# A change to a kernel

A Trainium2 kernel in raw Bass. Each change is traced through the code before it is run; then its result is given, and at the end why.

## The inputs

From the reference program:

~~~python
D_MODEL = 1024
BATCH = 1
SEQ = 1024
DEPTH = 1
CHUNK = 64
HEAD_DIM = 64
PLE_DIM = 256
EPS = 1e-6
A_HEADS = 8
A_KV_HEADS = 2
A_GROUP = A_HEADS // A_KV_HEADS
A_WINDOW = 128
A_BAND_CHUNKS = A_WINDOW // CHUNK
A_WIDTH = A_HEADS * HEAD_DIM
A_QKV = (A_HEADS + 2 * A_KV_HEADS) * HEAD_DIM
B_HEADS = 16
B_HEAD_DIM = 64
B_WIDTH = B_HEADS * B_HEAD_DIM
B_GROUPS = 2
B_STATE = 128
B_CONV = 4
B_XBC = B_WIDTH + 2 * B_GROUPS * B_STATE
B_IN = B_WIDTH + B_XBC + B_HEADS
C_HEADS = 8
C_WIDTH = C_HEADS * HEAD_DIM
C_LEFT_CHUNKS = 8
C_BAND_CHUNKS = C_LEFT_CHUNKS + 1
C_REL_FUTURE = CHUNK - 1
C_REL_PAST = 256
C_REL_SIZE = C_REL_FUTURE + C_REL_PAST + 1
C_QKV = 3 * C_WIDTH
MIX_WIDTH = A_WIDTH + B_WIDTH + C_WIDTH
IN_WIDTH = A_QKV + B_IN + C_QKV
PEER_HEADS = 8
PEER_KEYS = 128
PEER_EXPERTS = PEER_KEYS * PEER_KEYS
PEER_KEY_DIM = 256
PEER_TOPK = 16
PEER_TOKEN_BLOCK = 128
kernel_name = "hybrid_stream_swa_ssd_chunkrel_peer"
~~~

The reference program's inputs, by name, type and shape:

~~~text
x: float32 [1, 1024, 1024]
p: float32 [1, 1, 1024, 256]
mix_norm: float32 [1, 1024]
w_in: float32 [1, 1024, 4880]
a_q_norm: float32 [1, 64]
a_k_norm: float32 [1, 64]
a_sinks: float32 [1, 8]
a_out_norm: float32 [1, 512]
b_conv_w: float32 [1, 4, 1536]
b_conv_b: float32 [1, 1536]
b_dt_bias: float32 [1, 16]
b_a_log: float32 [1, 16]
b_d: float32 [1, 16]
b_out_norm: float32 [1, 1024]
c_q_norm: float32 [1, 64]
c_k_norm: float32 [1, 64]
c_rel_bias: float32 [1, 8, 320]
c_out_norm: float32 [1, 512]
w_out: float32 [1, 2048, 1024]
ffn_norm: float32 [1, 1024]
peer_w_query: float32 [1, 1024, 2048]
peer_sub_keys: float32 [1, 8, 2, 128, 128]
peer_u: float32 [1, 16384, 1024]
peer_v: float32 [1, 16384, 1024]
ple_norm: float32 [1, 1024]
ple_w_gate: float32 [1, 1024, 1024]
ple_w_proj: float32 [1, 256, 1024]
~~~

## The kernel

This version passes the check below. Parts that the changes do not touch are left out, as marked.

~~~python
from contextlib import ExitStack
import numpy as np
import concourse.bass as bass
from concourse import mybir
F32 = mybir.dt.float32
U32 = mybir.dt.uint32
ALU = mybir.AluOpType
ACT = mybir.ActivationFunctionType
AX = mybir.AxisListType
P = 128
SEQ, D = 1024, 1024
TILES = SEQ // P
# ... lines 13 to 30 left out
PH, PK, PKD, TOPK = 8, 128, 256, 16
KK = PH * TOPK
GT = 2
GROUPS = TILES // GT
# ... lines 35 to 43 left out
PART = 2 * TOPK
SEG_PARTS = 4
PARTS = KK // PART
BEHIND = PART + LAG
SLOTS = SEQ + BEHIND
LAST = TILES - 1
QUERY_UNITS = 4
# ... lines 51 to 63 left out
def blend(*lists):
    at = [((i + 0.5) / len(steps), n, i) for n, steps in enumerate(lists) for i in range(len(steps))]
# ... lines 66 to 68 left out
def tiles_of(g):
    return range(g * GT, g * GT + GT)
def c_items(g, half):
    return [(half * 4 + i, t) for i in range(4) for t in tiles_of(g)]
# ... lines 73 to 82 left out
def a_steps(g):
    pairs = [(t, p) for t in tiles_of(g) for p in range(A_PAIRS)]
# ... lines 85 to 87 left out
            out.append(("a_s", *pairs[i + 2]))
        if p == A_PAIRS - 1:
            out.append(("a_e", t))
        out.append(("a_v", t, p))
        if p == A_PAIRS - 1:
            out.append(("a_o", t))
        if i + 1 < len(pairs):
            out.append(("a_t", *pairs[i + 1]))
    return out
def project(g, unit):
    return [("p", g, unit, half) for half in range(2)]
def projected_steps(g):
    turn = lambda kind: [("c_turn", t, kind) for t in tiles_of(g)]
    (aq0, aq1), (ck0, ck1), (cq0, cq1), (cv0, cv1) = (project(g, unit) for unit in PROJECTED)
    sums = lambda unit: ("p_sum", g, unit)
    norm = lambda kind: ("hnorm", g, kind)
    if g:
        return ([("p", g, "akv", 1), aq0, sums("akv"), aq1, ck0, sums("aq"), ("root", g, "a"), ck1, norm("a"), sums("ck"), ("root", g, "ck"), cq0]
                + [("a_k", g)] + [("a_turn", t) for t in tiles_of(g)] + [norm("ck"), cq1] + turn("ck")
                + [cv0, sums("cq"), ("root", g, "cq"), cv1, norm("cq")])
    return ([("p", g, "akv", 1), aq0, sums("akv"), aq1, ck0, sums("aq"), ("root", g, "a"), norm("a"), ck1] + [("a_k", g)]
            + [("a_turn", t) for t in tiles_of(g)] + [sums("ck"), ("root", g, "ck"), norm("ck"), cq0, cq1] + turn("ck")
            + [cv0, sums("cq"), ("root", g, "cq"), norm("cq"), cv1] + turn("cq"))
def c_steps(g):
    out = []
    for half in range(2):
        items, units = c_items(g, half), c_units(g, half)
        ahead = 3
        out += [("c_s", g, half, n) for n in range(ahead)]
        for u, parts in enumerate(units):
            out.append(("c_u", g, half, u))
            for n, k in parts:
                if k == items[n][1] and ahead < len(items):
                    out.append(("c_s", g, half, ahead))
                    ahead += 1
            if u:
                out.append(("c_v", g, half, u - 1))
        out += [("c_v", g, half, len(units) - 1), ("c_o", g, half)]
    return out
def x_steps(g):
    between = {0: [("dt_soft", g)], 1: [("dt_end", g)], 3: [("cs", g)]} if g else {1: [("cs", g)]}
    out = [("dt", g)] if g else [("dt", g), ("dt_soft", g), ("dt_end", g)]
    for c in range(XCH):
        out.append(("x", g, c))
        out += between.get(c, [])
        if c:
            out.append(("x_conv", g, c - 1))
    return out + [("x_conv", g, XCH - 1)]
def scan_steps(t):
    halves = lambda kind: [(kind, t, c) for c in range(B_GROUPS)]
    sums = [("b_seg", t)] if t < GT else [("b_seg", t, i) for i in range(SEG_PARTS)]
    return sums + halves("b_turn") + [("b_cb", t)] + halves("b_off") + halves("b_diag") + halves("b_state")
def o_order(g):
    if g:
        return [(c, part) for c in range(2) for part in range(4)]
    return [(c, first + i) for first in (0, 2) for c in range(2) for i in range(2)]
def o_steps(g):
    if g == 0:
# ... lines 146 to 162 stand in the diff
    out = [] if g else [("n1", g), ("n1_r", g)]
    out += [("n1_t", t, half) for t in tiles_of(g) for half in range(2)]
    a = a_steps(g)
    if g:
        a = a[:3] + [("c_turn", t, "cq") for t in tiles_of(g)] + a[3:]
    out += projected_steps(g) + blend(a, x_steps(g))
    silu, bias = [("x_silu", g)], [("c_bias", g, 0), ("c_bias", g, 1)]
    c, o = c_steps(g), o_steps(g)
    z = [("zh", g, u, half) for u in range(2) for half in range(2)] if g else [("z", t, u) for u in range(2) for t in tiles_of(g)]
    first, second = (scan_steps(t) for t in tiles_of(g))
    gates = [("z_gate", t) for t in tiles_of(g)]
    turned = [[("y_t", "b", t, half) for half in range(2)] for t in tiles_of(g)]
    mixed = [("y_t", which, t, 0) for which in "ac" for t in tiles_of(g)]
    if g == 0:
        beside = blend([[step] for step in c[2:]], [silu + z[1:2], first[:1] + z[2:3]])
        out += bias + c[:2] + z[:1] + [step for steps in beside for step in steps] + [("y_n", g)] + z[3:] + mixed
        out += first[1:4] + second[:1] + first[4:6] + o[:1] + first[6:] + [("z_silu", g)] + gates[:1]
        out += second[1:4] + [("b_n", 0, 1)] + second[4:6] + o[1:2] + second[6:] + gates[1:] + [("b_n", 1, 1)]
# ... lines 181 to 189 stand in the diff
def turned_norm(t):
    return [("n2_t", t, half) for half in range(2)]
def first_tile():
    first, first_keys = query_of(0, 0)
    second, second_keys = query_of(0, 1)
    tops = [[("top", k, i) for i in range(6)] for k in range(2)]
    out = [("y_t", "b", 1, half) for half in range(2)] + own_o(1, (1, 0)) + turned_norm(0)
    out += first + [("un", 0)] + first_keys + tops[0] + [("g_exp", 0)] + tops[1] + [("g_norm", 0)]
    out += own_o(1, (1, 1), (0, 2)) + second[:1] + own_o(1, (0, 3)) + second[1:]
    return out + second_keys[:1] + own_o(1, (1, 2)) + second_keys[1:] + [("g_exp", 1)]
def second_tile():
    first, first_keys = query_of(1, 0)
    second, second_keys = query_of(1, 1)
    return [own_o(1, (1, 3)), [("n2", 1, 1)] + turned_norm(1) + first, first_keys[:1] + second[:1] + first_keys[1:],
            second[1:], second_keys]
def through_hbm(t):
    return t >= GT and t % GT > 0
def norm_no(t):
    return t if t < GT else GT - 1 + t // GT
PACE = dict(n1=0.2, n1_r=0.2, n1_t=1.2, p=4.7, a_k=0.7, a_turn=1.2, c_turn=1.2, a_s=0.9, a_t=1.2, a_v=0.9, c_s=1.2, c_u=1.2, c_v=0.9, x=3.7,
            dt=1.8, cs=0.4, z=4.7, zh=4.7, y_n=9.0, b_seg=1.4, b_turn=1.2, b_cb=1.0, b_off=4.0, b_diag=3.5, b_state=0.6, y_t=1.2, b_n=12.0, o=4.7, n2=4.0, o1=1.8, p1=1.8,
            n2_t=1.2, q_t=1.2, q_s=1.2)
def slot_steps(n):
    t, h, s = n // KK, n // TOPK % PH, n % TOPK
    out = [("slot", n)]
    k = n // TOPK + 2
    if 2 <= k < TILES * PH and 2 <= s <= 12 and s % 2 == 0:
        out.append(("top", k, s // 2 - 1))
    if 2 <= k - 1 < TILES * PH and s == 1:
        out.append(("g_exp", k - 1))
    if 2 <= k - 1 < TILES * PH and s == 6:
        out.append(("g_norm", k - 1))
    if n == 1:
        out.append(("g_norm", 1))
    if t < LAST and h == 6 and s == 8 and through_hbm(t + 1):
        out.append(("un_in", t + 1))
    if n < SEQ and n % PART == PART - 1:
# ... lines 227 to 233 stand in the diff
        out.append(("add", done // P))
    row = n + 3 - BEHIND
    if 0 <= row < SEQ and row % (EDGE * Q) == 0:
        out.append(("spread", row // (EDGE * Q)))
    return out
def gate_steps(t):
    return [("g_in", t), ("g_root", t), ("g_p", t), ("g_t", t, 0), ("g_t", t, 1), ("g_mm", t, 0), ("g_mm", t, 1), ("g_sig", t),
            ("g_ple", t, 0), ("g_ple", t, 1), ("g_out", t)]
def needs_sum(step):
    return step[0] not in ("g_in", "g_p", "g_ple")
def last_steps():
    return [("add", LAST)] + [step for step in gate_steps(LAST) if needs_sum(step)]
FRONT_SPANS = [(26, 229), (229, 481), (481, 733)]
GATE_AT = [740 + 38 * t for t in range(LAST)]
def slot_time(n):
    full = BEHIND
    return 1.3 * min(n, full) + 2.6 * max(0, n - full)
def before_slots():
    return front_steps(0) + first_tile()
def beside_slots():
    todo = {}
    def put(n, step):
        todo.setdefault(n, []).append(step)
    late = query_steps(0, [2, 3])
    for n, steps in enumerate(second_tile()):
        for step in steps:
            put(n, step)
    for i, step in enumerate(late):
        put(18 + 8 * i // len(late), step)
    for g, (begin, end) in zip(range(1, GROUPS), FRONT_SPANS):
        steps = front_steps(g) + query_steps(g, range(QUERY_UNITS))
        cost = np.cumsum([PACE.get(st[0], 0.2) for st in steps])
        n, first, last = begin, slot_time(begin), slot_time(end)
        for step, c in zip(steps, cost):
            while n < end - 1 and slot_time(n + 1) < first + (last - first) * c / cost[-1]:
                n += 1
            put(n, step)
    put(FRONT_SPANS[-1][1], ("g_load",))
    for m in range(TILES * PARTS):
        put(m * PART + 25, ("rows", m))
        put(m * PART + PART + 6, ("w_turn", m))
    for t, n in enumerate(GATE_AT):
        for i, step in enumerate(gate_steps(t)):
            put(n + (4 if n < SEQ else 6) * i, step)
    for i, step in enumerate(step for step in gate_steps(LAST) if not needs_sum(step)):
        put(SLOTS - 24 + 4 * i, step)
    return todo
def whole_program(later):
    out, todo = before_slots(), beside_slots()
    for n in range(SLOTS):
        out += slot_steps(n) + todo.get(n - later, [])
    return out + last_steps()
def by_scalar(kind, t):
    return t < LAST if kind == "g_t" else t >= GT
def v_rows(n):
    early = BEHIND - RV
    if early <= n < BEHIND:
# ... lines 291 to 295 left out
class BankPlan:
# ... lines 297 to 299 left out
    def take(self, key, pool, width, copies, counted=True, hold=False):
# ... lines 301 to 310 left out
        for b in place:
            self.last[b] = (name, begin + copies)
            self.used[b] = self.turn
            if hold:
# ... lines 315 to 319 left out
def plan_banks():
# ... lines 321 to 329 left out
    for n, step in order:
        kind, *at = step
        vacated = vacated or step == ("n1", 1) or kind == "p1"
        pool = range(4) if n >= 25 else range(6) if vacated else range(8)
        if kind == "p1":
            t, u, half = at
            if half == 0:
                plan.take(("p", t // GT, f"q{u}", t % GT), pool, 1, 1, hold=True)
            else:
                plan.release(("p", t // GT, f"q{u}", t % GT))
        elif kind == "p":
            g, unit, half = at
            for lt in range(GT):
                if half == 0 or unit == "akv":
                    plan.take(("p", g, unit, lt), pool, 1, copies_of.get(unit, 1), hold=True)
# ... lines 345 to 347 left out
        elif kind == "zh":
            g, u, half = at
            for t in tiles_of(g):
                if half == 0:
                    plan.take(("z", t, u), pool, 1, 1, hold=True)
            for t in tiles_of(g):
                if half:
                    plan.release(("z", t, u))
        elif kind == "o1":
            t, c, part = at
            if part == 0:
                plan.take(("o", t // GT, c, t % GT), range(4), 1, 1, hold=True)
            elif part == 3:
                plan.release(("o", t // GT, c, t % GT))
        elif kind == "o":
            g, c, part = at
            for lt in range(GT):
                if part == 0:
                    plan.take(("o", g, c, lt), pool if g else range(4), 1, 1, hold=True)
# ... lines 367 to 369 left out
        elif kind in ("a_s", "c_s"):
# ... lines 371 to 375 left out
        elif kind == "a_v" and at[1] == 0:
            plan.take(("a_out", at[0]), pool, 1, 1, counted=False, hold=True)
        elif kind == "a_o":
            plan.release(("a_out", at[0]))
        elif kind == "c_v" and at[2] == 0:
            plan.take(("c_out", at[0], at[1]), pool, 1, GT, counted=False, hold=True)
        elif kind == "c_o":
            plan.release(("c_out", at[0], at[1]))
        elif kind in ("g_mm", "g_ple") and at[1] == 0:
            plan.take((kind, at[0]), pool, 2, 1, hold=(kind == "g_ple" and at[0] == LAST))
        elif kind in singles:
# ... lines 387 to 397 left out
def ordinals(program, *kinds):
    return {step: n for n, step in enumerate(st for st in program if st[0] in kinds)}
class Trunk:
    def __init__(self, nc, ctx, io):
# ... lines 402 to 407 left out
        self.sq_no = {at: n for n, at in enumerate((g, unit, lt) for g in range(GROUPS) for unit in ("akv", "aq", "ck", "cq") for lt in range(GT))}
        self.pv_no = ordinals(program, "a_v", "c_v")
        self.root_no = ordinals(program, "root")
        self.half_no = {st: n for n, st in enumerate(st for st in program if (st[0] == "p" and st[3] == 0) or (st[0] in ("p1", "o1") and frees_block(*st)) or (st[0] == "o" and st[3] < 3) or (st[0] == "zh" and st[3] == 0))}
# ... lines 412 to 433 left out
        self.front = sb("front", [P, 26118])
# ... lines 435 to 492 left out
        self.head_row = in_yT(0, REL_SIZE)[0:C_HEADS]
        self.ext = in_yT(320, C_NEAR + P)[0:C_HEADS]
        self.neg = in_yT(1216, 512)
        self.wg = cut(0, 8192).rearrange("p (c n) -> p c n", n=D)
        self.wp = cut(8192, 2048).rearrange("p (c n) -> p c n", n=D)
        self.fT = cut(14336, 1024).rearrange("p (c n) -> p c n", n=P)
        self.gate = cut(15360, 1024)
        self.g_square = cut(16384, 1024)
        self.hg = cut(17408, 2048).rearrange("p (b n) -> p b n", n=D)
        self.p_tok = cut(19456, PLE)
        self.p_T = cut(19712, PLE).rearrange("p (c n) -> p c n", n=P)
        self.v_more = cut(19968, MORE_V * D).rearrange("p (b n) -> p b n", n=D)
        self.u_more = [cut(10240 + b * D, D) for b in range(MORE_U)]
        self.kept = [cut(19968 + (MORE_V + b) * D, D) for b in range(KEPT)]
        self.z_early = self.v_ring[:, 4:4 + GT, :]
        self.z_late = cut(18432, 2048).rearrange("p (t n) -> p t n", n=B_WIDTH)
        self.seg_early = [self.v_ring[:, 2 * t:2 * t + 2, :] for t in range(GT)]
        self.rs = sb("rs", [P, TILES])
        self.spread = sb("spread", [P, 32 + 2 * EDGE * Q * 32])
        self.wT = sb("wT", [P, PART])
        self.scores = sb("scores", [P, 2, PH, 2 * PK])
        self.top = sb("top", [P, 2, TOPK])
        self.top_i = sb("top_i", [P, 2, TOPK], U32)
        self.top_f = sb("top_f", [P, 2, TOPK])
        self.best = sb("best", [P, TOPK])
        self.best_i = sb("best_i", [P, TOPK], U32)
        self.pair_i = sb("pair_i", [P, 2, TOPK], U32)
        self.pair_f = sb("pair_f", [P, 2 * TOPK])
        self.hot = sb("hot", [P, 2 * TOPK, TOPK])
        self.cand = self.hot[:, 0:TOPK, :]
        self.halves = sb("halves", [P, 2, TOPK])
        self.steps16 = sb("steps16", [P, TOPK])
        self.row_f = sb("row_f", [P, 2, KK])
        self.idx_u = sb("idx_u", [P, 2, KK], U32)
        self.idx_v = sb("idx_v", [P, 2, PART], U32)
        self.gates = sb("gates", [P, 2, KK])
        self.negbest = sb("negbest", [P, 1])
        self.gexp = sb("gexp", [P, TOPK])
        self.gsum = sb("gsum", [P, 1])
        self.dots = sb("dots", [P, 2, KK])
        self.weights = sb("weights", [P, KK])
        self.g_ms = sb("g_ms", [P, 2])
        self.stream = dram("stream", (SEQ, D))
        self.after = dram("after", (SEQ, D))
        self.cs_rows = dram("cs_rows", (GT * B_HEADS, P))
        self.ext_rows = dram("ext_rows", (C_HEADS, C_NEAR + P))
        self.skew = dram("skew", (C_HEADS, P * (C_NEAR + P)))
        self.c_bias_all = dram("c_bias_all", (P, C_HEADS * C_NEAR))
        self.weights_in = io["weight_blocks"]
        self.o_chunks = [0, 12, 4, 8]
        in_ring = [u for u in range(GROUPS * UNITS) if u not in KEPT_BLOCKS]
        self.turn_of = {u: n for n, u in enumerate(in_ring)}
        self.in_ring = in_ring
        pieces = lambda ap: ap.rearrange("p b n -> p (b n)").rearrange("p (c n) -> p c n", n=UNIT)
        homes = [self.scores[:, 1]] + [self.v_ring[:, at:at + 2, :] for at in (6, 0, 2, 4)]
        self.kept_block = {u: pieces(home) for u, home in zip(KEPT_BLOCKS, homes)}
        self.block_end = {}
        for g in range(GROUPS):
            t = g * GT + GT - 1
            ends = ([("p", g, "akv", 1)] + [("p", g, unit, half) for unit in PROJECTED for half in range(2)]
                    + [("x", g, 2 * j + 1) for j in range(6)] + [("zh", g, u, half) if g else ("z", t, u) for u in range(2) for half in range(2)]
                    + o_steps(g) + own_o(t)
                    + [("p1", t, u, half) if u < (1 if g else 2) else ("p", g, f"q{u}", half) for u in range(QUERY_UNITS) for half in range(2)])
            for i, step in enumerate(ends):
                if g * UNITS + i in self.turn_of:
                    self.block_end.setdefault(step, []).append(self.turn_of[g * UNITS + i])
        sem = lambda name: ctx.enter_context(nc.semaphore(name))
        used = sorted({b.place for b in self.bank.values()})
        self.filled = {p: sem(f"filled_{p}") for p in used}
        self.copied = {p: sem(f"copied_{p}") for p in used}
        self.w_in = [sem(f"w{b}_in") for b in range(RW)]
        self.kept_in = {u: sem(f"kept_block{u}_in") for u in KEPT_BLOCKS}
        self.x_here = [sem(f"x{b}_in") for b in range(2)]
        self.bias_in = [sem(f"c_bias{b}_in") for b in range(2)]
        self.u_in = [sem(f"u{b}_in") for b in range(RU + MORE_U)]
        self.v_in = [sem(f"v{b}_in") for b in range(RV + MORE_V)]
        self.hg_in = [sem(f"hg{b}_in") for b in range(2)]
        self.h_in = [sem(f"h{b}_in") for b in range(2)]
        (self.consts_in, self.row_in, self.tile_here, self.tile_held, self.h_out, self.scores_taken, self.consts_made, self.a_dist, self.ext_made,
         self.ext_out, self.skew_out, self.skew_cut, self.far_made, self.a_bias_full, self.sub_here, self.rows_ready,
         self.qk_ready, self.sink_turned, self.zeroed, self.steps_made, self.row_gain_in, self.act_link, self.dve_link, self.w_free, self.n1_root,
         self.n1_rs, self.xn_full, self.sq_sum, self.rooted, self.hn_full, self.a_p_full, self.se_full, self.se_exp,
         self.pv_done, self.c_p_full, self.yn_root, self.yn_rs, self.yn_full, self.bn_root, self.bn_rs, self.bn_full,
         self.raw_full, self.conv_full, self.silu_full, self.dt_soft, self.dt_exp, self.dt_done, self.dtA_full, self.tables_full,
         self.cs_out, self.seg0_in, self.seg1_in, self.seg_exp, self.seg_rel, self.m_full, self.xend_full, self.off_added, self.state_full,
         self.z_full, self.gated, self.n2_root, self.n2_rs, self.un_full, self.un_kept,
         self.idx_full, self.best_full, self.gexp_full, self.gates_full, self.u_free, self.v_free, self.gelu_full, self.weights_full,
         self.spread_full, self.sum_full, self.after_out, self.wg_in, self.p_in, self.g_root, self.g_rs, self.g_done,
         self.stored) = (sem(name) for name in (
            "consts_in row_in tile_here tile_held h_out scores_taken consts_made a_dist ext_made "
            "ext_out skew_out skew_cut far_made a_bias_full sub_here rows_ready "
            "qk_ready sink_turned zeroed steps_made row_gain_in act_link dve_link w_free n1_root "
            "n1_rs xn_full sq_sum rooted hn_full a_p_full se_full se_exp "
            "pv_done c_p_full yn_root yn_rs yn_full bn_root bn_rs bn_full "
            "raw_full conv_full silu_full dt_soft dt_exp dt_done dtA_full tables_full "
            "cs_out seg0_in seg1_in seg_exp seg_rel m_full xend_full off_added state_full "
            "z_full gated n2_root n2_rs un_full un_kept "
            "idx_full best_full gexp_full gates_full u_free v_free gelu_full weights_full "
            "spread_full sum_full after_out wg_in p_in g_root g_rs g_done "
            "stored").split())
    def const_parts(self):
        at, parts = 0, []
        for n in CONSTS.values():
            parts.append(self.consts[:, at:at + n])
            at += n
        return parts
    def u_slot(self, n):
        if n < GROW_U:
            return self.u_ring[:, n % RU, :], self.u_in[n % RU], n // RU * 16 + 16
        turn, slot = divmod(n - GROW_U, RU + MORE_U)
        if slot < MORE_U:
            return self.u_more[slot], self.u_in[RU + slot], turn * 16 + 16
        return self.u_ring[:, slot - MORE_U, :], self.u_in[slot - MORE_U], (GROW_U // RU + turn) * 16 + 16
    def h_of(self, t):
        return self.tile_io[:, t, :] if t < GT else self.h[:, t % GT, :]
    def sum_of(self, t):
        return self.kept[t - LAST + KEPT] if LAST - KEPT <= t < LAST else self.hg[:, t % 2, :]
    def c_logits_of(self, no):
        return self.third_logits if no % 3 == 2 else self.c_logits[:, no % 3, :]
    def z_of(self, g):
        return self.z_late if g else self.z_early
    def seg_of(self, t):
        return self.seg_early[t].rearrange("p b (h l) -> p (b h) l", l=P) if t < GT else self.seg
# ... lines 616 to 620 left out
    def block_src(self, u):
        g, i = divmod(u, UNITS)
        if U_O <= i < U_Q:
            c, part = o_order(g)[i - U_O]
# ... lines 625 to 633 left out
def sync_program(nc, sp, k, io):
# ... lines 635 to 644 left out
    def load_block(turn):
        u = k.in_ring[turn]
        if turn >= RW:
# ... lines 648 to 652 left out
            elif end[0] == "o1":
# ... lines 654 to 694 left out
        for lt in range(GT):
# ... lines 696 to 699 left out
    def keep_tiles(g):
        for t in filter(through_hbm, tiles_of(g)):
            sp.wait_ge(k.un_full, t + 1)
            sp.dma_start(rows(k.stream, t), k.h_of(t)).then_inc(k.h_out, 16)
        if g + 1 < GROUPS:
            for lt in range(GT):
                filled(("o", g, 1, lt))
            for t in tiles_of(g + 1):
# ... lines 708 to 719 left out
    def gate_weights():
        for lt in range(GT):
            filled(("q_s", LAST - GT + 1 + lt, QUERY_UNITS - 1))
# ... lines 723 to 742 left out
    for step in whole_program(LATER["SP"]):
# ... lines 744 to 782 left out
        elif kind == "n2" and (at[0] + at[1]) % GT == 0:
# ... lines 784 to 799 left out
def gpsimd_program(nc, pool, k, io):
# ... lines 801 to 817 left out
    def front_gone():
        pool.wait_ge(k.tile_held, GROUPS - 1)
        pool.wait_ge(k.h_out, 16 * (GROUPS - 1))
        for lt in range(GT):
            b = k.bank["q_s", LAST - GT + 1 + lt, QUERY_UNITS - 1]
# ... lines 823 to 836 left out
    def gather_v(n):
        m, r = divmod(n, PART)
        column = r % Q * (PART // Q) + r // Q
# ... lines 840 to 849 left out
    for kind, *at in whole_program(0):
        if kind == "slot":
            if at[0] < SEQ:
# ... lines 853 to 855 left out
def scalar_program(nc, act, k):
# ... lines 857 to 867 left out
    def n1(g):
# ... lines 869 to 873 left out
        for lt in range(GT):
# ... lines 875 to 879 left out
        for lt in range(GT):
# ... lines 881 to 894 left out
    def project(g, unit, half):
        if half == 0:
            return
        for lt, t in enumerate(tiles_of(g)):
# ... lines 899 to 921 left out
        at, n = dict(a=(0, 20), ck=(20, 16), cq=(36, 16))[kind]
# ... lines 923 to 925 left out
    def a_k(g):
# ... lines 927 to 929 left out
        for lt, t in enumerate(tiles_of(g)):
# ... lines 931 to 933 left out
        lt = t % GT
# ... lines 935 to 937 left out
        lt = t % GT
# ... lines 939 to 942 left out
        o, lt = t * A_PAIRS + p, t % GT
# ... lines 944 to 954 left out
        part = k.a_sink[:, t % GT, :]
        act_fn(part, part, ACT.Exp, scale=-1.0).then_inc(k.se_exp, 1)
    def c_s(g, half, n):
        i, t = c_items(g, half)[n]
        o, lt = (g * 2 + half) * 8 + n, t % GT
        copied(("c_s", g, half, n))
        part = k.c_logits_of(o)[:, 0:len(c_keys(t)) * P]
        act_fn(part, part, ACT.Exp, bias=k.c_neg[:, lt, i:i + 1], scale=-1.0, accum_out=k.c_sum[:, lt, i:i + 1]).then_inc(k.c_p_full, 1)
# ... lines 963 to 1000 left out
    def y_n(g):
# ... lines 1002 to 1005 left out
        parts = [y[:, lt, :] for y in (k.y_a, k.y_c) for lt in range(GT)]
        for i, part in enumerate(parts):
# ... lines 1008 to 1010 left out
        for i, part in enumerate(parts):
            act_fn(part, part, ACT.Copy, scale=k.ms[:, 2 + i:3 + i]).then_inc(k.yn_full, 1)
    def b_seg_part(t, i):
        g, lt = divmod(t, GT)
# ... lines 1015 to 1030 left out
        lt, seg = t % GT, k.seg_of(t)
# ... lines 1032 to 1054 left out
    def z_silu(g):
        for t in tiles_of(g):
# ... lines 1057 to 1063 left out
        at = 6 + t % GT
# ... lines 1065 to 1072 left out
    def n2(t, n):
        g = t // GT
        for lt in range(t % GT, t % GT + n):
# ... lines 1076 to 1079 left out
    def hold(t):
# ... lines 1081 to 1085 left out
        lt = t % GT
# ... lines 1087 to 1100 left out
    def gelu(m):
        act.wait_ge(k.u_free, (m + 1) * PART)
        part = k.dots[:, m // PARTS % 2, m % PARTS * PART:(m % PARTS + 1) * PART]
        act_fn(part, part, ACT.Gelu).then_inc(k.gelu_full, 1)
    def w_turn(m):
        _, ps, copied_ = filled(("w_turn", m))
        act_fn(k.wT[:], ps[:, 0:PART], ACT.Copy).then_inc(copied_, 1)
    def rows_of_values(m):
        _, ps, copied_ = filled(("rows", m))
        if m >= 2:
            _, here, count = k.v_slot((m - 1) * PART - 1)
            act.wait_ge(here, count)
        act_fn(k.idx_v[:, m % 2, :], ps[:, 0:PART], ACT.Copy).then_inc(copied_, 1)
# ... lines 1114 to 1121 left out
        at = dict(a=0, b=4 + 4 * half, c=12)[which]
# ... lines 1123 to 1127 left out
    def spread_weights(b):
        copied(("w_turn", b * EDGE * Q // PART))
# ... lines 1130 to 1133 left out
        for s in range(Q):
            own = slice(s * PART, (s + 1) * PART)
# ... lines 1136 to 1163 left out
    for step in whole_program(LATER["ACT"]):
        kind, *at = step
        if kind == "n1":
            n1(*at)
        elif kind == "n1_r":
# ... lines 1169 to 1202 left out
        elif kind == "zh":
            g, u, half = at
            if half:
                for t in tiles_of(g):
# ... lines 1207 to 1221 left out
        elif kind == "n2":
            n2(*at)
        elif kind == "n2_t":
            n2_t(*at)
        elif kind == "hold":
            hold(*at)
# ... lines 1228 to 1253 left out
def vector_program(nc, dve, k):
# ... lines 1255 to 1296 left out
        lt = t % GT
# ... lines 1298 to 1300 left out
        for lt in range(GT):
# ... lines 1302 to 1308 left out
        at, n = dict(a=(0, 20), ck=(20, 16), cq=(36, 16))[kind]
        chain.link(nc.vector.reciprocal(k.hm[:, at:at + n], k.hm[:, at:at + n]))
        for lt in range(GT):
# ... lines 1312 to 1325 left out
        o, (g, lt) = t * A_PAIRS + p, divmod(t, GT)
# ... lines 1327 to 1338 left out
        lt = t % GT
# ... lines 1340 to 1343 left out
        lt = t % GT
# ... lines 1345 to 1362 left out
        o, lt, n = (g * 2 + half) * 8 + no, t % GT, len(c_keys(t)) * P
# ... lines 1364 to 1373 left out
        for lt in range(GT):
# ... lines 1375 to 1406 left out
        n = GT * B_HEADS
        dve.wait_ge(copied_, b.begin + (3 if g else 4))
        tt(k.to_end[:], ps[:, 2 * P:2 * P + n], k.cs[:], ALU.subtract).then_inc(copied_, 1)
    def of_heads(table, t, c):
        at = t % GT * B_HEADS + c * 8
        return spread_heads(table[:, at:at + 8], 8)
    def b_turn(t, c):
        _, ps, copied_ = filled(("b_turn", t, c))
        cols = slice(c * B_HALF, (c + 1) * B_HALF)
        tt(heads(k.xdt[:, cols]), heads(ps), of_heads(k.dt, t, c), ALU.mult).then_inc(copied_, 1)
        if t < GT:
            tt(heads(k.y_b[:, t % GT, cols]), heads(ps), spread_heads(k.rows[:, 2, c * 8:c * 8 + 8], 8), ALU.mult).then_inc(copied_, 1)
    def b_cb(t):
        _, ps, copied_ = filled(("b_cb", t))
        tt(heads(k.cbm, P), heads(ps[:, 2 * P:4 * P], P), k.tri[:].unsqueeze(1).broadcast_to([P, B_GROUPS, P]), ALU.mult).then_inc(copied_, 1)
    def b_off(t, c):
        g, o = t // GT, t * B_GROUPS + c
        b, ps, copied_ = filled(("b_off", t, c))
        if c == 0:
            dve.wait_ge(k.tables_full, g + 1)
        cols = slice(c * B_HALF, (c + 1) * B_HALF)
        if t < GT:
            tt(heads(k.xend[:, cols]), heads(ps), of_heads(k.from_start, t, c), ALU.mult).then_inc(copied_, 1)
        tt(heads(k.state[:, cols]), heads(k.state[:, cols]), of_heads(k.whole, t, c), ALU.mult).then_inc(k.state_full, 1)
        if c == 0:
            dve.wait_ge(k.seg_exp, t + 1)
            copied(("b_cb", t))
        part = k.seg_of(t)[:, c * 8:c * 8 + 8, :]
        tt(part, part, k.cbm[:, c * P:(c + 1) * P].unsqueeze(1).broadcast_to([P, 8, P]), ALU.mult).then_inc(k.m_full, 1)
        dve.wait_ge(copied_, b.done)
        copied(("b_turn", t, c))
        y = k.y_b[:, t % GT, cols]
        tt(y, y, k.xend[:, cols], ALU.add).then_inc(k.off_added, 1)
        dve.wait_ge(k.off_added, o + 1)
        tt(heads(k.xend[:, cols]), heads(k.xdt[:, cols]), of_heads(k.to_end, t, c), ALU.mult).then_inc(k.xend_full, 1)
    def b_diag(t, c):
        _, ps, copied_ = filled(("b_diag", t, c))
        y = k.y_b[:, t % GT, c * B_HALF:(c + 1) * B_HALF]
        tt(y, ps, y, ALU.add).then_inc(copied_, 1)
    def b_state(t, c):
        _, ps, copied_ = filled(("b_state", t, c))
        dve.wait_ge(k.state_full, t * B_GROUPS + c + 1)
        part = k.state[:, c * B_HALF:(c + 1) * B_HALF]
        tt(part, ps, part, ALU.add).then_inc(copied_, 1)
    def z_gate(t):
        dve.wait_ge(k.z_full, t // GT + 1)
        for c in range(B_GROUPS):
            copied(("b_diag", t, c))
        y = k.y_b[:, t % GT, :]
        tt(y, y, k.z_of(t // GT)[:, t % GT, :], ALU.mult).then_inc(k.gated, 1)
    def y_t(which, t, half):
        _, ps, copied_ = filled(("y_t", which, t, half))
        lt = t % GT
        at = dict(a=0, b=4 + 4 * half, c=12)[which]
        tt(k.yT[:, at:at + 4, lt * P:(lt + 1) * P], ps.rearrange("p (c n) -> p c n", n=P),
           k.out_gain[:, at:at + 4].unsqueeze(2).broadcast_to([P, 4, P]), ALU.mult).then_inc(copied_, 1)
    def o_half(g, c, lt):
        _, ps, copied_ = filled(("o", g, c, lt))
# ... lines 1465 to 1477 stand in the diff
            dve.wait_ge(k.row_gain_in, 16)
        inverse(k.n2_root, t + 1, k.rs[:, t:t + n], k.n2_rs)
        dve.wait_ge(k.n2_rs, t + 1)
        for lt in range(t % GT, t % GT + n):
            stt(k.un[:, lt, :], k.h_of(g * GT + lt), k.rs[:, g * GT + lt:g * GT + lt + 1], k.gain_row[:], ALU.mult, ALU.mult).then_inc(k.un_full, 1)
    def sixteen_best(vals, idx, src, scratch):
        chain.link(nc.vector.max(vals[:, 0:8], src))
        chain.link(nc.vector.max_index(idx[:, 0:8], vals[:, 0:8], src))
        chain.link(nc.vector.match_replace(scratch, vals[:, 0:8], src, -3e38))
        chain.link(nc.vector.max(vals[:, 8:16], scratch))
        return nc.vector.max_index(idx[:, 8:16], vals[:, 8:16], scratch)
    def top(kk, step):
        if step < 2:
            t, head = divmod(kk, PH)
            if step == 0:
                copied(("q_s", t, head // 2))
            part = k.scores[:, t % 2, head, step * PK:(step + 1) * PK]
            last = sixteen_best(k.top[:, step, :], k.top_i[:, step, :], part, part)
            if step:
                last.then_inc(k.scores_taken, 1)
            else:
                chain.link(last)
        elif step == 2:
            dve.wait_ge(k.scores_taken, kk + 1)
            chain.link(nc.vector.tensor_copy(k.top_f[:], k.top_i[:]))
            chain.link(tt(k.cand, k.top[:, 0, :].unsqueeze(2).broadcast_to([P, TOPK, TOPK]),
                          k.top[:, 1:2, :].broadcast_to([P, TOPK, TOPK]), ALU.add))
        elif step == 3:
            if kk:
                dve.wait_ge(k.gexp_full, kk)
            flat = k.cand.rearrange("p a b -> p (a b)")
            chain.link(sixteen_best(k.best[:], k.best_i[:], flat, flat))
        elif step == 4:
            if kk == 0:
                dve.wait_ge(k.steps_made, 1)
            chain.link(ts(k.pair_i[:, 0, :], k.best_i[:], 4, None, ALU.logical_shift_right))
            chain.link(ts(k.pair_i[:, 1, :], k.best_i[:], 15, None, ALU.bitwise_and))
            chain.link(nc.vector.tensor_copy(k.pair_f[:], k.pair_i[:].rearrange("p a b -> p (a b)")))
            chain.link(tt(k.hot[:], k.pair_f[:].unsqueeze(2).broadcast_to([P, 2 * TOPK, TOPK]),
                          k.steps16[:].unsqueeze(1).broadcast_to([P, 2 * TOPK, TOPK]), ALU.is_equal))
            by_side = k.hot[:].rearrange("p (a s) b -> p a s b", a=2)
            chain.link(tt(by_side, by_side, k.top_f[:].unsqueeze(2).broadcast_to([P, 2, TOPK, TOPK]), ALU.mult))
            chain.link(nc.vector.tensor_reduce(k.halves[:], by_side, axis=AX.X, op=ALU.add))
        else:
            par, at = kk // PH % 2, kk % PH * TOPK
            if kk >= 2 * PH:
                b = k.bank["rows", (kk - 2 * PH) // 2]
                dve.wait_ge(k.filled[b.place], b.n + 1)
                _, here, count = k.u_slot((kk - 2 * PH + 1) * TOPK - 1)
                dve.wait_ge(here, count)
            chain.link(stt(k.row_f[:, par, at:at + TOPK], k.halves[:, 0, :], float(PK), k.halves[:, 1, :], ALU.mult, ALU.add))
            nc.vector.tensor_copy(k.idx_u[:, par, at:at + TOPK], k.row_f[:, par, at:at + TOPK]).then_inc(k.idx_full, 1)
            ts(k.negbest[:], k.best[:, 0:1], -1.0, None, ALU.mult).then_inc(k.best_full, 1)
    def g_norm(kk):
        dve.wait_ge(k.gexp_full, kk + 1)
        chain.link(nc.vector.reciprocal(k.gsum[:], k.gsum[:]))
        at = kk % PH * TOPK
# ... lines 1535 to 1554 left out
    def weigh(m):
# ... lines 1556 to 1560 left out
        t, part = m // PARTS, slice(m % PARTS * PART, (m % PARTS + 1) * PART)
        tt(k.weights[:, part], k.dots[:, t % 2, part], k.gates[:, t % 2, part], ALU.mult).then_inc(k.weights_full, 1)
    def add_values(t):
        dve.wait_ge(k.v_free, (t + 1) * STEPS)
        dve.wait_ge(k.un_kept, t + 1)
        if t == LAST - KEPT:
            dve.wait_ge(k.tile_held, GROUPS - 1)
            dve.wait_ge(k.h_out, 16 * (GROUPS - 1))
            for lt in range(GT):
                filled(("q_s", LAST - GT + 1 + lt, QUERY_UNITS - 1))
# ... lines 1571 to 1594 left out
        tt(k.gate, ps, k.gate, ALU.mult).then_inc(copied_, 1)
        dve.wait_ge(copied_, b.done)
        tt(k.sum_of(t), k.sum_of(t), k.gate, ALU.add).then_inc(k.g_done, 1)
    for step in whole_program(LATER["DVE"]):
        kind, *at = step
        if kind == "n1_r":
            for lt, t in enumerate(tiles_of(at[0])):
                inverse(k.n1_root, t + 1, k.ms[:, lt:lt + 1], k.n1_rs)
            if at[0] == 0:
                make_a_bias()
        elif kind == "n1_t" and not by_scalar("n1_t", at[0]):
            n1_t(*at)
        elif kind == "p_sum":
            square_sums(*at)
            if step == ("p_sum", 0, "akv"):
                make_c_bias()
            elif step == ("p_sum", 0, "aq"):
                scale_gains()
        elif kind == "hnorm":
            head_roots(*at)
        elif kind == "a_s":
            a_s(*at)
        elif kind == "a_e":
            a_sinks(*at)
        elif kind == "a_o":
            a_o(*at)
        elif kind == "c_bias":
            far_bias(*at)
        elif kind == "c_s":
            c_s(*at)
        elif kind == "c_o":
            c_o(*at)
        elif kind == "x_conv":
            x_conv(*at)
        elif kind == "dt_soft":
            dt(*at)
            dt_soft(*at)
        elif kind == "dt_end":
            dt_end(*at)
        elif kind == "cs":
            cs(*at)
        elif kind == "y_n":
            inverse(k.yn_root, at[0] + 1, k.ms[:, 2:6], k.yn_rs)
        elif kind == "b_turn":
            b_turn(*at)
        elif kind == "b_cb":
            b_cb(*at)
        elif kind == "b_off":
            b_off(*at)
        elif kind == "b_diag":
            b_diag(*at)
        elif kind == "b_state":
            b_state(*at)
        elif kind == "z_gate":
            z_gate(*at)
        elif kind == "b_n":
            t, n = at
# ... lines 1652 to 1661 stand in the diff
            top(*at)
        elif kind == "g_norm":
            g_norm(*at)
        elif kind == "un":
            keep_un(*at)
        elif kind == "slot" and at[0] < SEQ:
            dot(*at)
        elif kind == "weigh":
            weigh(*at)
        elif kind == "add":
            add_values(*at)
        elif kind == "g_root":
            inverse(k.g_root, at[0] + 1, k.g_ms[:, 0:1], k.g_rs)
        elif kind == "g_t" and not by_scalar("g_t", at[0]):
            g_t(*at)
        elif kind == "g_out":
            g_out(*at)
def tensor_program(nc, pe, k):
    mm, turn = nc.tensor.matmul, nc.tensor.transpose
    ident = k.ident[:]
    centres = k.spread
    def open_(key):
        b = k.bank[key]
        for place, count in b.waits:
            pe.wait_ge(k.copied[place], count)
        return again(key)
    def again(key):
        b = k.bank[key]
        return k.place[b.place], k.filled[b.place]
    def copied(key):
        b = k.bank[key]
        pe.wait_ge(k.copied[b.place], b.done)
    def block(g, i):
        u = g * UNITS + i
        if u in k.kept_in:
            pe.wait_ge(k.kept_in[u], 16)
        else:
            turn_ = k.turn_of[u]
            pe.wait_ge(k.w_in[turn_ % RW], 16 * (turn_ // RW + 1))
        return k.block(u)
    def cols(t):
        return slice(t % GT * P, (t % GT + 1) * P)
    def n1_t(t, half):
        pe.wait_ge(k.xn_full, t + 1)
        ps, filled = open_(("n1_t", t, half))
        for c in range(4):
            at = (4 * half + c) * P
            last = turn(ps[:, c * P:(c + 1) * P], k.xn[:, t % GT, at:at + P], ident)
        last.then_inc(filled, 1)
    def project(g, unit, half):
        if unit == "akv":
            for t in tiles_of(g):
                for part in range(2):
                    copied(("n1_t", t, part))
            w = block(g, U_AKV)
            for lt, t in enumerate(tiles_of(g)):
                ps, filled = open_(("p", g, unit, lt))
# ... lines 1719 to 1726 left out
        for lt, t in enumerate(tiles_of(g)):
# ... lines 1728 to 1751 left out
        for lt in range(GT):
# ... lines 1753 to 1821 left out
    def c_u(g, half, u):
        parts, items = c_units(g, half)[u], c_items(g, half)
        first = (g * 2 + half) * 8
        pe.wait_ge(k.c_p_full, first + parts[-1][0] + 1)
        ps, filled = open_(("c_u", g, half, u))
        for j, (n, kt) in enumerate(parts):
            at = (kt - c_keys(items[n][1])[0]) * P
            last = turn(ps[:, j * P:(j + 1) * P], k.c_logits_of(first + n)[:, at:at + P], ident)
        last.then_inc(filled, 1)
    def c_v(g, half, u):
        parts, items = c_units(g, half)[u], c_items(g, half)
# ... lines 1833 to 1838 left out
        for j, (n, kt) in enumerate(parts):
# ... lines 1840 to 1854 left out
        for lt in range(GT):
# ... lines 1856 to 1914 left out
    def z_half(g, u, half):
        w = block(g, U_Z + 2 * u + half)
        for t in tiles_of(g):
# ... lines 1918 to 1924 left out
    def o(g, c, part):
        w = block(g, U_O + o_order(g).index((c, part)))
        if c == 0:
            for t in tiles_of(g):
                copied(("y_t", *(("a", t, 0), ("c", t, 0), ("b", t, 0), ("b", t, 1))[part]))
        for lt, t in enumerate(tiles_of(g)):
            ps, filled = again(("o", g, c, lt)) if part else open_(("o", g, c, lt))
            for j in range(WCH):
                last = mm(ps, k.yT[:, k.o_chunks[part] + j, cols(t)], w[:, j, :], start=(part == 0 and j == 0), stop=(part == 3 and j == WCH - 1))
            if part == 3:
                last.then_inc(filled, 1)
        if part < 3:
            last.then_inc(k.w_free, 1)
    def own_part(t, c, part):
        w = block(t // GT, U_O + o_order(t // GT).index((c, part)))
        if c == 0:
            copied(("y_t", "b", t, part - 2))
        ps, filled = again(("o", t // GT, c, t % GT)) if part else open_(("o", t // GT, c, t % GT))
        for j in range(WCH):
            last = mm(ps, k.yT[:, k.o_chunks[part] + j, cols(t)], w[:, j, :], start=(part == 0 and j == 0), stop=(part == 3 and j == WCH - 1))
        if part == 3:
            last.then_inc(filled, 1)
        elif frees_block("o1", t, c, part):
            last.then_inc(k.w_free, 1)
# ... lines 1949 to 1969 left out
    def turn_part(ps, src):
        for s in range(Q):
            last = mm(ps[s * PART:(s + 1) * PART, 0:PART], src, every_fourth[:, s, :], start=True, stop=True)
        return last
    def rows_of_values(m):
        pe.wait_ge(k.idx_full, 2 * (m + 1))
        ps, filled = open_(("rows", m))
        turn_part(ps, k.row_f[:, m // PARTS % 2, m % PARTS * PART:(m % PARTS + 1) * PART]).then_inc(filled, 1)
    def w_turn(m):
        pe.wait_ge(k.weights_full, m + 1)
        ps, filled = open_(("w_turn", m))
        turn_part(ps, k.weights[:, m % PARTS * PART:(m % PARTS + 1) * PART]).then_inc(filled, 1)
    def values(t, c):
# ... lines 1983 to 1993 left out
        for half in range(2):
            for j in range(Q):
                row, _, _ = k.v_slot(t * P + c * Q + j)
                at = 32 + (c % (2 * EDGE) * Q + j) * 32 - c % (PART // Q) * Q
# ... lines 1998 to 2042 left out
    for step in whole_program(LATER["PE"]):
# ... lines 2044 to 2092 left out
        elif kind == "o1":
            own_part(*at)
# ... lines 2095 to 2139 left out
def weight_blocks(w_in, w_out, w_query):
# ... lines 2141 to 2145 left out
    for at in [0, c0 + C_WIDTH, c0, c0 + 2 * C_WIDTH]:
# ... lines 2147 to 2150 left out
    for c in range(2):
        blocks += [laid(w_out[first * P:first * P + rows, c * UNIT:(c + 1) * UNIT]) for first in (0, 12, 4, 8)]
    for u in range(QUERY_UNITS):
        blocks += halves(w_query, u * UNIT)
    return np.ascontiguousarray(np.stack(blocks)), laid(w_in[:, x0 + B_XBC:x0 + B_XBC + B_HEADS])
def constants(of, dt_weights):
# ... lines 2157 to 2160 left out
    parts = [by_channel(of("mix_norm"))] + [by_channel(of(name)) for name in ("a_out_norm", "b_out_norm", "c_out_norm", "ple_norm")]
    parts += [twice(of(name)) for name in ("a_q_norm", "a_k_norm", "c_q_norm", "c_k_norm")] + [repeated(of("a_sinks"))]
    parts += [repeated(of(name)) for name in ("b_dt_bias", "b_a_log", "b_d")] + [taps, by_channel(of("b_conv_b")), dt_weights]
    return np.ascontiguousarray(np.concatenate(parts, axis=1))
def kernel(**inputs):
# ... lines 2166 to 2169 left out
    of = lambda name: np.asarray(inputs[name])[0]
# ... lines 2171 to 2174 left out
    out = nc.dram_tensor("out", (1, SEQ, D), F32, kind="ExternalOutput").ap()
# ... lines 2176 to 2178 left out
~~~

## The check

Each version is built for the chip and then run in the instruction-level simulator with its race detector on. The run must end, and the outputs must be finite and agree with the reference within bounds. A version can fail by a data race, a semaphore race, a deadlock, NaN or inf, wrong values, a read of memory that it has not written, or a refusal by the build. The simulator fills memory that was never written with NaN and refuses most reads of bytes that still belong to an earlier tile.

## Change 1, to the kernel above

~~~diff
--- before.py
+++ after.py
@@ -146,17 +146,22 @@
         return [("o", g, c, part) for c, part in o_order(g)[:2]]
     return [("o", g, c, part) for c, part in o_order(g)[:6]]
 def own_o(t, *parts):
-    return [("o1", t, c, part) for c, part in parts or o_order(t // GT)[6 if t >= GT else 2:]]
+    steps = [("o1", t, c, part) for c, part in parts or o_order(t // GT)[6 if t >= GT else 2:]]
+    if t >= GT:
+        return steps
+    return [st for step in steps for st in [step] + [("o_add", *step[1:3])] * (step[3] == 3)]
 def query_steps(g, units):
     out = []
     for u in units:
         if g and u == 0:
             first, second = ([("p1", t, u, half) for half in range(2)] for t in tiles_of(g))
-            out += turned_norm(g * GT) + first[:1] + turned_norm(g * GT + 1) + second[:1] + [("hold", g * GT)] + first[1:] + second[1:]
+            out += turned_norm(g * GT) + first[:1] + [("o_add", g * GT + 1, 1), ("n2", g * GT + 1, 1)] + turned_norm(g * GT + 1) + second[:1] + [("hold", g * GT)] + first[1:] + second[1:]
         else:
             out += project(g, f"q{u}")
+        if u == QUERY_UNITS - 2 and g + 1 < GROUPS:
+            out = out[:-2] + [("n1", g + 1)] + out[-2:]
         if u == QUERY_UNITS - 1 and g + 1 < GROUPS:
-            out = out[:-2] + [("n1", g + 1)] + out[-2:] + [("n1_r", g + 1)]
+            out = out[:-2] + [("n1_r", g + 1)] + out[-2:]
         out += [(st, t, u) for st in ("q_t", "q_s") for t in tiles_of(g)]
     return out
 def front_steps(g):
@@ -181,9 +186,9 @@
         out += turned[0] + own_o(0) + [("n2", 0, 1)]
     else:
         out += silu + bias + c + [("y_n", g)] + z + first[:SEG_PARTS] + mixed + first[SEG_PARTS:] + second + [("z_silu", g)] + gates + [("b_n", g * GT, GT)]
-        out += o[:2] + turned[0] + turned[1] + o[2:]
-        for t in tiles_of(g):
-            out += own_o(t) + [("n2", t, 1)]
+        out += o[:2] + turned[0] + turned[1] + o[2:5] + [("o_add", t, 0) for t in tiles_of(g)] + o[5:]
+        first, second = (own_o(t) for t in tiles_of(g))
+        out += first + second[:1] + [("o_add", g * GT, 1), ("n2", g * GT, 1)] + second[1:]
     return out
 def query_of(t, u):
     return [("p1", t, u, half) for half in range(2)], [("q_t", t, u), ("q_s", t, u)]
@@ -227,7 +232,7 @@
         out.append(("gelu", n // PART))
     if t < LAST and h == PH - 1 and s == TOPK - 1:
         out.append(("un", t + 1))
-    if PART < n <= SEQ + 1 and n % PART == 1:
+    if PART < n <= SEQ + 3 and n % PART == 3:
         out.append(("weigh", n // PART - 1))
     done = n - P - BEHIND
     if done % P == 0 and done >= 0:
@@ -1465,13 +1470,6 @@
         dve.wait_ge(k.h_in[lt], 16 * (g + 1))
         h = k.h_of(g * GT + lt)[:, c * UNIT:(c + 1) * UNIT]
         tt(h, ps, h, ALU.add).then_inc(copied_, 1)
-    def own_part(t, c, part):
-        if part == 3:
-            o_half(t // GT, c, t % GT)
-    def o(g, c, part):
-        if c == 0 and part == 3:
-            for lt in range(GT):
-                o_half(g, c, lt)
     def n2(t, n):
         g = t // GT
         if t == 0:
@@ -1652,10 +1650,9 @@
             inverse(k.bn_root, norm_no(t) + 1, k.ms[:, 6 + t % GT:6 + t % GT + n], k.bn_rs)
         elif kind == "y_t" and not by_scalar("y_t", at[1]):
             y_t(*at)
-        elif kind == "o1":
-            own_part(*at)
-        elif kind == "o":
-            o(*at)
+        elif kind == "o_add":
+            t, c = at
+            o_half(t // GT, c, t % GT)
         elif kind == "n2":
             n2(*at)
         elif kind == "top":
~~~

### Trace

1. Diff, in order.
 - `own_o`: for t < GT, appends `("o_add", t, c)` after each part 3. `query_steps`: `o_add`/`n2` of the group's second tile go behind the first `p1`; `n1(g+1)` moves one query unit earlier, `n1_r` inside the last unit.
 - `front_steps` (g ≥ 1): `o_add` for c=0 after `o[2:5]`; the first tile's c=1 `o_add` and its `n2` go behind the second tile's first own part.
 - `slot_steps`: `weigh` from n%32==1 to n%32==3.
 - Vector: `o`/`o1` handlers removed, `o_add` calls the same `o_half`.
 - No buffer or semaphore is added. Touched: banks `("o", g, c, lt)`, `h_of`, `un`, `xn`, `weights`, and every list built from `own_o`.

2. `weigh`: `("weigh", n // PART - 1)` at n = 35 gives m=0, at n = 67 m=1. The last is n = SEQ+3 = 1027, m = 31. `w_turn` m stands at 32m+38 and `weigh` m at 32m+35. For m=0 this is 35 before 38, for m=31 it is 1027 before 1030. PE also waits `weights_full >= m + 1`. Each m appears once, so this closes.

3. Is every `o_half` still called once, after its bank is filled?
 - g=0: `o_order(0)` = (0,0),(0,1),(1,0),(1,1),(0,2),(0,3),(1,2),(1,3). `o_steps(0)` gives the first two. `own_o(0)` gives the rest for tile 0 with both adds. Tile 1 has `own_o(1,(0,3))` in `first_tile` and `own_o(1,(1,3))` in `second_tile`, each followed by its add, and `n2(1,1)` comes after.
 - g≥1: `o` = (0,0)..(0,3),(1,0),(1,1). `o[2:5]` contains (0,3), then the c=0 adds for both tiles. For c=1, tile g·GT is added before its `n2`, and tile g·GT+1 in `query_steps` before its `n2`. All four are present.
 - `o_half` begins with `filled(("o", g, c, lt))`, and its add posts `copied_`. The removed handlers hold no other wait. This closes.

4. Can PE reuse an `o` bank before the delayed add? `open_` waits `copied` of each earlier user in `b.waits`, so the read is protected. A cycle would need DVE to wait, before its own `o_add`, on the new bank user or on work held behind it. (1,0) precedes the c=0 adds, but no printed DVE step in that stretch reads c=1. The choice of bank and the slot work between `n2_t` and `o_add(t1, 1)` lie in omitted lines; no cycle is shown.

5. `n1(g+1)` earlier: it reads the next group's tiles and writes `xn`. `xn` was read by `n1_t(g)` far earlier in the front; the waits at the start of `n1` are left out. `n1_r` still follows `n1` and precedes the next `n1_t`. Nothing printed contradicts it.

6. Who else consumes `own_o`? `Trunk.__init__` does, positionally:
 `+ o_steps(g) + own_o(t)` then `for i, step in enumerate(ends): if g * UNITS + i in self.turn_of: self.block_end.setdefault(step, []).append(...)`.
 The list must hold one entry per weight block. For g=0: akv 1, projected 8, x 6, z 4 make 19. `o_steps(0)` is 2, `own_o(1)` was 6, queries 8. That is 35, which matches the blocks made by `weight_blocks` (1+8+6+4+8+8).

7. After the change, `own_o(1)` with no parts has t=1 < GT. It returns (1,0),(1,1),(0,2),(0,3),`o_add 0`,(1,2),(1,3),`o_add 1`, which is 8 entries. The g=0 list has 37. Indices by hand:
 - i=21..24: (1,0),(1,1),(0,2),(0,3), as before.
 - i=25: `("o_add", 1, 0)`; before, `("o1", 1, 1, 2)`.
 - i=26: `("o1", 1, 1, 2)`; before, `("o1", 1, 1, 3)`.
 - i=27: `("o1", 1, 1, 3)`; before, `("p1", 1, 0, 0)`.
 - i=28: `("o_add", 1, 1)`; before, `("p1", 1, 0, 1)`.
 - i=29: `("p1", 1, 0, 0)`; before, `("p1", 1, 1, 0)`.
 - i=34: `("p", 0, "q2", 1)`; before, `("p", 0, "q3", 1)`.
 - i=35, 36: the q3 halves, landing on u = 35 and 36, which are group 1's first blocks.
 Groups g≥1 return no adds, so their lists stay at 35, and u = 35, 36 get a second, correct entry.

8. Does PE use the same shifted table? `own_part` calls `block(t // GT, U_O + o_order(t // GT).index((c, part)))`. (1,1,3) is index 7 of `o_order(0)`, u = 19+7 = 26. So PE reads block 26 in `("o1",1,1,3)`, while `ends` has `("o1",1,1,2)` in block 26's place. Likewise PE reads block 27 in `p1` q0 half 0, which `block_end` ends one block early, and the rest of the ring's blocks through 34 also end too soon.

9. Does anything protect the ring slot? `load_block(turn)` takes `u = k.in_ring[turn]`, and for `turn >= RW` waits by a variable `end` with a branch `elif end[0] == "o1":`. The lookup of `end` is omitted, but these tuples have the shape of the `block_end` keys, the only printed table of block ends. A wait on a step listed too early does not prove that the block itself was consumed. The load that replaces such a block may then write its ring slot while PE has yet to read it. PE's `w_in` wait is a ≥, which a later fill does not block. PE and the DMA thus share the slot with no order. The Trainium skill's overview says engines run in parallel unless a semaphore stands between them.

10. Could blocks 25–34 be outside the ring? Then the shift would not matter. `KEPT_BLOCKS` has only five homes, and the range affected is ten blocks plus the duplicate at 35 and 36, so at least five shifted entries remain in the ring. The question closes against the change. An `end` of `o_add` also has no printed branch; which omitted branch it falls to, or whether that raises at build, is not decidable here. The duplicated turns for u = 35 and 36 could also trigger a second load.

11. Weighing: the adds, the `weigh` shift and the bank reuse all hold on the printed lines. The positional `ends` list does not: group 0 block ends are shifted by one and then two entries, releasing ring slots before their matmuls. The forecast is a data race between a weight load and PE's read, with a build error on the `o_add` key as the next possibility.

Verdict before the run: it fails with a data race (chance of passing: 9 in 100).

### Result

The version failed with a data race.

~~~text
RaceCondition: Single-core race (core 0)
READ(front) without proper synchronization with prior op WRITE(front) that updates w2_in to 144, but this READ only waited on w2_in >= 128. The prior op is SDMA packets on HWDGE queue of SP (qSPDynamicHW) engines 0,1,2,3,4,5,6,7,8,9,10,11,12,13,14,15 (#69 on engine 0).
Prior Instruction I-165 :  SP DMACopy wait:S[filled_b3]>=10 out=[dt.float32@front_set+4096:[[26118, 128], [1, 2048]]] in=[dt.float32@weight_blocks_set+8126464:[[2048, 128], [1, 2048]]] queue=qSPDynamicHW mode=Copy oob_is_err=True cce_op=AluOpType.bypass single_packet=False ant_dge_precooked=True  update:S[w2_in]+=16
Current Instruction I-20446 :  PE Matmult wait:S[copied_b4]>=24 out=[dt.float32@ps_set+2048:[[4096, 128], [1, 512]]] in=[dt.float32@front_set+4096:[[26118, 128], [1, 512]], dt.float32@front_set+6272:[[26118, 128], [1, 128]]] start_tensor_calc=True stop_tensor_calc=False tile_size=(128, 128) tile_position=(0, 0) 
~~~

## Trying a fix

Steps 7 to 9 found this. I-165 loads block 31 (8126464 / 262144) after `filled_b3` >= 10, likely the wait for `("o1", 1, 1, 3)`, now the listed end of block 27. I-20446, likely `("p1", 1, 0, 0)`, still reads block 27 behind `w2_in` >= 128. `ends` needs only weight-reading steps.

~~~diff
--- before.py
+++ after.py
@@ -557,5 +557,5 @@
             ends = ([("p", g, "akv", 1)] + [("p", g, unit, half) for unit in PROJECTED for half in range(2)]
                     + [("x", g, 2 * j + 1) for j in range(6)] + [("zh", g, u, half) if g else ("z", t, u) for u in range(2) for half in range(2)]
-                    + o_steps(g) + own_o(t)
+                    + o_steps(g) + [st for st in own_o(t) if st[0] == "o1"]
                     + [("p1", t, u, half) if u < (1 if g else 2) else ("p", g, f"q{u}", half) for u in range(QUERY_UNITS) for half in range(2)])
             for i, step in enumerate(ends):
~~~

Without the `o_add` entries, group 0 again has 35 ends, so each block index meets its last reader and blocks 35 and 36 have one end each. The program order and the delayed adds stay as the change made them. The risk is a second fault that this race hid: the earlier `n1`, the later `n2` of the second tile, or the banks and counts planned in left-out lines. Nothing printed points to one, so a pass is likely. Chance of passing: 83 in 100.

The patched version passed the check.

The pass confirms that the shifted `ends` list was the fault; the patched version was not run on a chip. The patch cures it: only the `o_add` entries leave the table, while the delayed adds, the earlier `n1` and the later `weigh` all stay, and nothing printed is given up. The step names that the try gave to both instructions rest on the left-out `load_block` and `p1` lines.

## Why change 1 failed

The rule comes from the code: `block_end` is filled by position in `ends`, so each group's list needs exactly 35 entries, one per weight block in reading order. Before the change `own_o` returned only steps that read a block, which kept position and block equal.

A chip would be exposed too: nothing orders the SP load against the matmul, and the Trainium skill's overview makes unsynchronised access to the same memory a real hazard (not run).

The trace in hindsight. The forecast was right. Steps 6 and 7 decided it, by counting 37 entries against 35 blocks; step 9 carried the shift to the slot overwrite. Step 8's first example was block 26; the reported pair is likely block 27, which step 8 also lists. The build error that steps 10 and 11 left open did not occur, since the failing version reached the simulator, and the patched version takes the `o_add` entries out of `ends`. Steps 9 and 10 rested on the omitted `load_block` lookup and `KEPT_BLOCKS`. Steps 4 and 5 left bank choice and the waits of `n1` open, and the pass supports them under the checker only.

To carry over. When a step-list builder gains a new kind of step, find every caller that uses the list by position, such as a table pairing entries with weight blocks, and recount its length against the blocks.
